# A change to a kernel

A Trainium2 kernel in raw Bass. Each change is traced through the code before it is run; then its result is given, and at the end why.

## The inputs

From the reference program:

~~~python
D_MODEL = 1024
BATCH = 1
SEQ = 512
DEPTH = 2
HEAD_DIM = 64
FOX_HEADS = 8
NSA_HEADS = 8
NSA_KV_HEADS = 2
NSA_GROUP = NSA_HEADS // NSA_KV_HEADS
CMP_BLOCK = 32
CMP_STRIDE = 16
CMP_HIDDEN = 4 * HEAD_DIM
SEL_BLOCK = 64
SEL_TOPK = 16
WINDOW = 512
Q_BLOCK = 128
ROPE_THETA = 500000.0
ROPE_DIM = HEAD_DIM // 4
D_FF = 4 * D_MODEL
RMS_EPS = 1e-6
FORGET_BIAS_INIT = 3.0
FORCE_SCORE = 1e6
NEG_BIG = -1e30
FOX_W = FOX_HEADS * HEAD_DIM
NSA_W = NSA_HEADS * HEAD_DIM
KV_W = NSA_KV_HEADS * HEAD_DIM
SPLITS = (FOX_W, FOX_W, FOX_W, FOX_HEADS, NSA_W, 6 * KV_W, 3 * NSA_HEADS, D_MODEL, D_MODEL)
D_IN = sum(SPLITS)
GRID_W = 64
ROPE_THETA_2 = 10000.0
EPS = 1e-6
PLE_DIM = 256
MLA_HEADS = 8
MLA_Q_LORA = 256
MLA_KV_LORA = 128
MLA_NOPE = 64
MLA_ROPE = 32
MLA_V = 64
GLA_HEADS = 4
GLA_DK = 64
GLA_DV = 128
GLA_GATE_RANK = 16
GLA_GATE_NORM = 16.0
GLA_CHUNK = 64
GQA_HEADS = 16
GQA_KV_HEADS = 4
GQA_HEAD_DIM = 64
N_EXPERTS = 16
EC_CAPACITY_FACTOR = 2
EXPERT_FF = 1024
def setup_inputs(seed=0):
    out = dict(first_inputs(seed))
    for name, value in second_inputs(seed + 1).items():
        if name != "x":
            out[name + "_2"] = value
    return out
def setup_inputs(seed=0):
    import zlib
    import numpy as np
    out = dict(_drawn_inputs(seed))
    spreads = {}
    factors = {'norm_mix': 5.205,
     'b_forget': 3.276,
     'cmp_pos': 8.0,
     'cmp_b1': 8.0,
     'cmp_b2': 6.051,
     'norm_mlp': 3.282,
     'mla_q_norm_2': 8.0,
     'mla_kv_norm_2': 8.0,
     'gla_gate_b_fwd_2': 8.0,
     'gla_gate_w_bwd_2': 3.178,
     'gla_gate_b_bwd_2': 8.0,
     'gla_norm_2': 8.0,
     'gqa_q_norm_2': 8.0,
     'gqa_k_norm_2': 8.0,
     'ple_gate_b_2': 8.0}
    for name, (base, spread) in spreads.items():
        noise = np.random.default_rng([zlib.crc32(name.encode()), seed]).standard_normal(out[name].shape)
        drawn = base * np.exp(spread * noise) if base else spread * noise
        out[name] = __import__('jax').numpy.asarray(drawn.astype(out[name].dtype))
    for name, factor in factors.items():
        out[name] = (out[name] * factor).astype(out[name].dtype)
    return out
~~~

## The kernel

This version passes the check below. Parts that the changes do not touch are left out, as marked.

~~~python
from contextlib import ExitStack, contextmanager
import itertools
import numpy as np
import concourse.bass as bass
from concourse import mybir
F32 = mybir.dt.float32
F32R = mybir.dt.float32r
U32 = mybir.dt.uint32
ALU = mybir.AluOpType
ACT = mybir.ActivationFunctionType
AX = mybir.AxisListType
P = 128
T = 512
TT = T // P
D = 1024
DC = D // P
BANK = 512
NB = 8
# ... lines 19 to 38 left out
GC = 64
# ... lines 40 to 46 left out
class Chain:
    def __init__(self, eng, sem, base=0):
        self.eng, self.sem, self.n = eng, sem, base
    def step(self, ins):
        ins.then_inc(self.sem, 1)
        self.n = self.n + 1
        return ins
    def wait(self):
        self.eng.wait_ge(self.sem, self.n)
    def link(self, ins):
        self.step(ins)
        self.wait()
# ... lines 59 to 67 left out
def stage(nc, label, names, clear=()):
    with ExitStack() as ctx:
        sems = {n: ctx.enter_context(nc.semaphore(f"{label}_{n}_{next(SERIAL)}")) for n in names.split()}
        with nc.Block() as block:
            yield block, Names(**sems)
        for run in runs_of(list(sems.values()) + list(clear)):
            nc.sync.sem_clear(run)
        nc.all_engine_barrier(sem_only=True)
# ... lines 76 to 100 left out
def out(rows, cols, mm, a=None, v=None, behind=0, run=None, bank=None, first=True, final=True, needs=None):
    return Names(rows=rows, cols=cols, mm=mm, a=a, v=v, behind=behind, run=run, bank=bank, first=first, final=final, needs=needs)
def tile(kc, n, load, outs, fence=False, raw=False):
    return Names(kc=kc, n=n, load=load, outs=outs, fence=fence, raw=raw)
def flips(C, src, dst, n=DC, loads=()):
    return Names(C=C, src=src, dst=dst, n=n, loads=list(loads), rms=None)
# ... lines 107 to 109 left out
    rows = norm_rows_of(ring)
    return Names(C=C, src=lambda i, j: rows[:, i, j * P:(j + 1) * P], dst=h, n=DC,
                 loads=[(gain, gain_dram.rearrange("(j p) -> p j", p=P))], rms=Names(gain=gain))
def beside(names, sp, pe, act, dve, pool, sp_after=()):
    return Names(names=names, sp=sp, pe=pe, act=act, dve=dve, pool=pool, sp_after=dict(sp_after))
def gemm(nc, label, ps, ring, tiles, pre=0, nxt=(), lead=None, also=(), side=None, banks=NB):
# ... lines 116 to 119 left out
    with ExitStack() as ctx:
# ... lines 121 to 133 left out
        last = [sum(len(os) for os in outs_of[:n + 1]) for n in range(len(tiles))]
# ... lines 135 to 141 left out
        parts = min(4, first)
# ... lines 143 to 149 left out
        bank = [k % banks if o.bank is None else o.bank for k, o in enumerate(outs)]
        before = [max((j for j in range(k) if bank[j] == bank[k] and (outs[j].a or outs[j].v)), default=None) for k in range(len(outs))]
        names = "out_done hi_done split evac_a evac_v chain_a chain_v loaded also flipped lead_hi lead_done"
        with stage(nc, label, f"{names} {side.names}" if side else names, clear=ready) as (block, s):
# ... lines 154 to 235 left out
            def _(act):
                chain = Chain(act, s.chain_a)
# ... lines 238 to 274 left out
            def _(dve):
                chain = Chain(dve, s.chain_v)
# ... lines 277 to 321 left out
    return out(rows, T, [m for j, k in enumerate(ks) for m in products(w[:, j, c0:c0 + rows], acts[:, k, :])], **evac)
def tm(w, acts, i, c0, cols, ks, **evac):
    return out(P, cols, [m for j, k in enumerate(ks) for m in products(acts[:, k, i * P:(i + 1) * P], w[:, j, c0:c0 + cols])], **evac)
def to(dst, eng, scale=1.0, func=ACT.Copy):
# ... lines 326 to 328 left out
def split_into(nc, label, jobs):
    with stage(nc, label, "hi_done done") as (block, s):
# ... lines 331 to 335 left out
        def _(dve):
            for n, (src, dst, scale) in enumerate(jobs):
                dve.wait_ge(s.hi_done, n + 1)
                if scale is None:
                    ins = dve.tensor_tensor(dst.lo, src, dst.hi.bitcast(F32), ALU.subtract)
                else:
                    ins = dve.scalar_tensor_tensor(dst.lo, src, scale, dst.hi.bitcast(F32), ALU.mult, ALU.subtract)
# ... lines 343 to 368 left out
def attention(nc, label, ps, C, groups, kind, oT, ring, nxt, cmp=None, scratch=None):
# ... lines 370 to 387 left out
    with ExitStack() as ctx:
# ... lines 389 to 402 left out
        with stage(nc, label, names) as (block, s):
# ... lines 404 to 416 left out
            def _(pe):
                def scores(u):
                    g, i = units[u]
                    n = keys(i)
                    if u >= 2:
                        pe.wait_ge(s.exped, 2 * (u - 1))
                    banks = [ps[:, S_BANK + 2 * (u % 2) + a, :] for a in range(2)]
                    more = []
                    for a in range(2):
                        if groups[g].bias:
                            more.append((a, *groups[g].bias(a, n), 0, n))
                    for a in range(2):
                        if kind == "causal":
                            more.append((a, C.ident_r[:, :], C.tri_neg[:, :], n - P, n))
                    for a in range(2):
                        q, k = groups[g].qk(a)
                        mm = pe.matmul(banks[a][:, 0:n], q[:, i * P:(i + 1) * P], k[:, 0:n], start=True, stop=not more)
                    if cmp and u == 0:
                        pe.wait_ge(s.sel_made, 1)
                    for j, (a, lhsT, rhs, lo, hi) in enumerate(more):
                        mm = pe.matmul(banks[a][:, lo:hi], lhsT, rhs, start=False, stop=(j >= len(more) - 2))
                    mm.then_inc(s.scored, 1)
# ... lines 439 to 449 left out
                def mix(g, kb):
                    opens = g == 0 or closes(g - 1)
                    if kb == 0:
                        landed(pe, TT * g + TT - 1)
                        if cmp and g == 0:
                            pe.wait_ge(s.c_copied, 2)
                        if opens and chunks_done[g] - closes(g) > 1:
                            pe.wait_ge(s.o_done, chunks_done[g] - closes(g) - 1)
                        if pieces[g]:
                            r = groups[g].cmp
                            for a in range(2):
                                mm = pe.matmul(ps[64 * a:64 * a + 64, bank_of(g), :], cmp.v[r, :], pcT[r, a, :], start=True, stop=False)
                            mm.then_inc(s.mixed, 1)
                    q0 = first_q(kb)
                    for a in range(2):
                        mm = pe.matmul(ps[64 * a:64 * a + 64, bank_of(g), q0:T], groups[g].v(a, kb), probsT[:, g % sets, a, kb, q0:T],
                                       start=(opens and kb == 0 and not pieces[g]), stop=(closes(g) and kb == TT - 1))
                    mm.then_inc(s.mixed, 1)
# ... lines 468 to 499 left out
            def _(act):
                def exponentials(u):
# ... lines 502 to 508 left out
                    for a in range(2):
                        act.activation(probs[:, u % (LAG + 1), a, 0:n], ps[:, S_BANK + 2 * (u % 2) + a, 0:n], ACT.Exp,
                                       bias=top[:, u % 8, a:a + 1], accum_out=total[:, u % 8, a:a + 1],
                                       scale=groups[g].sharp(i)[:, a:a + 1] if groups[g].sharp else 1.0).then_inc(s.exped, 1)
# ... lines 513 to 520 left out
                def keep(g):
                    if closes(g):
                        act.wait_ge(s.mixed, mixed_by[g])
                        act.activation(oT.hi[:, groups[g].chunk, :], ps[:, bank_of(g), :], ACT.Copy).then_inc(s.o_hi, 1)
# ... lines 525 to 555 left out
            def _(dve):
# ... lines 557 to 580 left out
                def keep(g):
                    if closes(g):
                        c = groups[g].chunk
                        dve.wait_ge(s.o_hi, chunks_done[g])
                        dve.tensor_tensor(oT.lo[:, c, :], ps[:, bank_of(g), :], oT.hi[:, c, :].bitcast(F32), ALU.subtract).then_inc(s.o_done, 1)
                v = pc[:, :, :, :, :].rearrange("p a i r n -> p (a i r) n") if cmp else None
                for step in range(nu + LAG + 2 + TT):
# ... lines 588 to 603 left out
                    if cmp and step == C_SCORES + 2:
# ... lines 605 to 610 left out
                        for a in range(2):
                            ins = dve.tensor_tensor(r[:, a], r[:, a], cmp.gate[:, a], ALU.mult)
# ... lines 613 to 620 left out
    act_chain.link(act.activation(t, t, ACT.Exp, scale=-1.0))
    act.activation(t, t, ACT.Ln, bias=1.0).then_inc(dve_ready, 1)
# ... lines 623 to 632 left out
def block1_layer(nc, ps, ring, C, x, I, l, pre, nxt):
    with ExitStack() as ctx:
# ... lines 635 to 640 left out
        with ExitStack() as c2:
# ... lines 642 to 688 left out
            with ExitStack() as c3:
# ... lines 690 to 692 left out
                groups = []
                for c in range(4):
                    groups.append(Names(chunk=c, qk=lambda a, c=c: (qa[rows(a), c, :], ka[rows(a), c, :]),
                                        v=lambda a, kb, c=c: va[:, kb, 128 * c + 64 * a:128 * c + 64 * a + 64],
                                        bias=lambda a, n, c=c: (sel[:, 2 * c + a, :], negc[:, 0:n]), gate=None, cmp=None, sharp=None))
                for c in range(4):
                    for b, kk in ((1, ksd), (2, kwd)):
                        groups.append(Names(chunk=4 + c, qk=lambda a, c=c, kk=kk: (qb[rows(a), c, :], kk[rows(a), c // 2, :]),
                                            v=lambda a, kb, c=c, b=b: vsw[:, kb, (b - 1) * 128 + c // 2 * 64:(b - 1) * 128 + c // 2 * 64 + 64],
                                            bias=None, gate=lambda a, i, c=c, b=b: g[:, i, 6 * c + 3 * a + b:6 * c + 3 * a + b + 1],
# ... lines 703 to 706 left out
        with ExitStack() as c2:
            mixed = pair(nc, c2, "mixed", [P, DC, T])
# ... lines 709 to 741 left out
def mix_tiles(I, l, sga, sgb):
# ... lines 743 to 745 left out
    def second(j):
        def v(e, p, st):
            mixed = mixed_of[0]
# ... lines 749 to 759 left out
def residual_tiles(w, actT, chunks, add, row0=0, needs=None, pairwise=False):
    held, quarters = [], chunks // 4
    def piece(w, c, i, q, **more):
        return out(P, 512, [m for j in range(4) for m in products(actT[:, 4 * q + j, i * P:(i + 1) * P], w[:, j, :])],
                   bank=4 * c + i, first=(q == 0), needs=needs(q) if needs and c == 0 and i == 0 else None, **more)
# ... lines 765 to 784 left out
def rms_beside(C, ring, x, junk, front, back):
    rows, st = norm_rows_of(ring), C.norm_st
    SUMS, BIAS, STD = 0, 2, 3
    def square(c, i):
        def go(act, s):
            act.wait_ge(s.evac_v, s.done_v[(front if c == 0 else back) + i])
            act.activation(junk(c, i), x[:, i, 512 * c:512 * c + 512], ACT.Square, accum_out=st[:, SUMS + c, i:i + 1]).then_inc(s.n_squared, 1)
            if c == 1:
                act.wait_ge(s.n_squared, TT + i + 1)
                act.wait_ge(s.n_bias, 1)
                act.activation(st[:, STD, i:i + 1], st[:, SUMS + 1, i:i + 1], ACT.Sqrt, scale=1.0 / D, bias=st[:, BIAS, i:i + 1]).then_inc(s.n_std, 1)
# ... lines 796 to 799 left out
    def scale(*tokens):
        def go(dve, s):
            for i in tokens:
                dve.wait_ge(s.n_std, i + 1)
                dve.reciprocal(C.rstd[:, i:i + 1], st[:, STD, i:i + 1]).then_inc(s.n_rstd, 1)
# ... lines 805 to 809 left out
def first_rows(nc, C, x, ring, nxt):
    rows, st = norm_rows_of(ring), C.norm_st
    with stage(nc, "n0", "squared std rstd scaled") as (block, s):
# ... lines 813 to 816 left out
        def _(act):
            for i in range(TT):
                act.activation(rows[:, i, :], x[:, i, :], ACT.Square, accum_out=st[:, 0, i:i + 1]).then_inc(s.squared, 1)
                act.wait_ge(s.squared, i + 1)
                act.activation(st[:, 1, i:i + 1], st[:, 0, i:i + 1], ACT.Sqrt, scale=1.0 / D, bias=C.eps[:, :]).then_inc(s.std, 1)
        @block.vector
        def _(dve):
            for i in range(TT):
                dve.wait_ge(s.std, i + 1)
                dve.reciprocal(C.rstd[:, i:i + 1], st[:, 1, i:i + 1]).then_inc(s.rstd, 1)
                dve.wait_ge(s.rstd, i + 1)
                dve.tensor_scalar(rows[:, i, :], x[:, i, :], C.rstd[:, i:i + 1], None, ALU.mult).then_inc(s.scaled, 1)
def final_norm_beside(C, x, grow, gain_dram, at):
    def sp(sp, s):
        sp.dma_start(grow[:, :], gain_dram.rearrange("(a n) -> a n", a=1).broadcast_to([P, D])).then_inc(s.n_gain, 16)
    def scale(i):
# ... lines 833 to 837 left out
def layer_norm_beside(nc, ctx, C, x, gain_dram, bias_dram, label):
    FRONT, BACK = 4, 10
    rows = ctx.enter_context(sbuf(nc, f"{label}_rows", [P, 2, D], F32))
    stats = ctx.enter_context(sbuf(nc, f"{label}_stats", [P, TT, 2, 6], F32))
    st = ctx.enter_context(sbuf(nc, f"{label}_st", [P, TT, 4], F32))
    def sp(sp, s):
        for n, dram in enumerate((gain_dram, bias_dram)):
            sp.dma_start(rows[:, n, :], dram.rearrange("(a n) -> a n", a=1).broadcast_to([P, D])).then_inc(s.l_rows, 16)
# ... lines 846 to 854 left out
    def finish(dve, s, i):
# ... lines 856 to 860 left out
        dve.reciprocal(st[:, i, 3:4], st[:, i, 2:3]).then_inc(s.l_less, 1)
        dve.wait_ge(s.l_less, 2 * i + 2)
        dve.scalar_tensor_tensor(d, d, st[:, i, 3:4], rows[:, 1, :], ALU.mult, ALU.add).then_inc(s.l_done, 1)
    def row(i, both=True):
# ... lines 865 to 868 left out
    def deviation(i):
        def go(act, s):
            act.wait_ge(s.l_moments, i + 1)
            act.activation(st[:, i, 2:3], st[:, i, 1:2], ACT.Sqrt, bias=C.eps[:, :]).then_inc(s.l_std, 1)
# ... lines 873 to 875 left out
def compress_tables(nc, ctx, I, l, b1):
    def sb(name, shape):
        return ctx.enter_context(sbuf(nc, name, shape, F32))
    cols = sb("ccols", [P, 32])
# ... lines 880 to 882 left out
    rows = [(t.fb, I["b_forget"][l].rearrange("(h a) -> h a", a=1))]
# ... lines 884 to 911 left out
def prepare_beside(ps, C, I, fg, g, kvc, negc, rotated, sga, sgb, tail, small, small_loads):
# ... lines 913 to 928 left out
    def load_small(sp, s):
        for dst, src in loads:
            sp.dma_start(dst, src).then_inc(s.small_in, 16)
# ... lines 932 to 959 left out
    def pool(pool, s):
        pool.memset(tmp, 0.0).then_inc(s.r_zeroed, 1)
        pool.memset(ones, 1.0).then_inc(s.zeroed, 1)
        pool.memset(h_tm, 0.0).then_inc(s.zeroed, 1)
        pool.memset(negc[:, :].bitcast(F32), 0.0).then_inc(s.zeroed, 1)
        pool.memset(kcmp, 0.0).then_inc(s.zeroed, 1)
        pool.memset(vcmp, 0.0).then_inc(s.zeroed, 1)
# ... lines 967 to 977 left out
    def blocks_ready(pe, s):
        pe.wait_ge(s.blocks, 1)
        pe.wait_ge(s.small_in, 16 * len(loads))
    def gelu_ready(act, s):
        act.wait_ge(s.zeroed, 5)
# ... lines 983 to 1004 left out
    def forget(act, s):
        c = Chain(act, s.f_chain_a)
        act.wait_ge(s.small_in, 16 * len(loads))
# ... lines 1008 to 1015 left out
    def keep_keys(act, s):
        act.wait_ge(s.k_done, 1)
        act.wait_ge(s.zeroed, 5)
        act.activation(kcmp[:, :, 0:N_CMP], ps[:, K_BANK, 0:2 * N_CMP].rearrange("p (g n) -> p g n", g=2), ACT.Identity, bias=b2k).then_inc(s.k_kept, 1)
    def forget_done(act, s):
        act.wait_ge(s.f_done, 1)
    def make_blocks(dve, s):
        dve.wait_ge(s.small_in, 16 * len(loads))
        dve.wait_ge(s.evac_a, s.done_a[OUT_BLOCKS])
        dve.wait_ge(s.evac_v, s.done_v[OUT_BLOCKS])
        for a in range(2):
            for n in range(2):
                v = kvc[:, 2 * a + n, :].rearrange("p (m t two) -> p t m two", t=8, two=2)
                for half in range(2):
                    ins = dve.tensor_tensor(blk[:, a, 8 * half:8 * half + 8, n * N_CMP:(n + 1) * N_CMP], v[:, :, half:half + N_CMP, 0],
                                            pos[:, a, 8 * half:8 * half + 8].unsqueeze(2).broadcast_to([P, 8, N_CMP]), ALU.add)
        ins.then_inc(s.blocks, 1)
    def sum_logs(dve, s):
# ... lines 1034 to 1039 left out
        dve.wait_ge(s.zeroed, 5)
# ... lines 1041 to 1043 left out
    def keep_values(dve, s):
        dve.wait_ge(s.v_done, 1)
        dve.wait_ge(s.zeroed, 5)
        for n in range(4):
            ins = dve.tensor_tensor(vcmp[32 * n:32 * n + N_CMP, :], ps[0:N_CMP, V_BANK, n // 2 * HD:(n // 2 + 1) * HD], b2v[0:N_CMP, :], ALU.add)
# ... lines 1049 to 1061 left out
    side.update(kcmp=kcmp, vcmp=vcmp, h_tm=h_tm, blk=blk, b1=b1)
    return side
def sums_norm(nc, label, ps, C, jobs, add, back, ring=None, nxt=()):
    n_jobs, m = len(jobs), back.shape[0]
    with ExitStack() as ctx:
# ... lines 1067 to 1069 left out
        with stage(nc, label, "squared ones_ready summed std inverse split spread scaled") as (block, s):
# ... lines 1071 to 1075 left out
            def _(act):
                for n, (x, _) in enumerate(jobs):
                    if n >= 4:
                        act.wait_ge(s.summed, n - 3)
                    act.activation(sq[:, n % 4, :], x, ACT.Square).then_inc(s.squared, 1)
                act.activation(back_r[:, :, :], back, ACT.Copy).then_inc(s.ones_ready, 1)
                act.wait_ge(s.summed, n_jobs)
                act.activation(r[:, 0, :], ps[0:m, 0, :], ACT.Sqrt, bias=C.eps[0:m, :]).then_inc(s.std, 1)
            @block.vector
            def _(dve):
                dve.wait_ge(s.std, 1)
                dve.reciprocal(r[:, 1, :], r[:, 0, :]).then_inc(s.inverse, 1)
                dve.wait_ge(s.inverse, 1)
                dve.tensor_copy(rs.hi[:, :], r[:, 1, :]).then_inc(s.inverse, 1)
                dve.wait_ge(s.inverse, 2)
                dve.tensor_tensor(rs.lo[:, :], r[:, 1, :], rs.hi[:, :].bitcast(F32), ALU.subtract).then_inc(s.split, 1)
                for n, (x, gain) in enumerate(jobs):
                    dve.wait_ge(s.spread, n + 1)
                    dve.scalar_tensor_tensor(x, x, gain, ps[:, 1 + n % 7, :], ALU.mult, ALU.mult).then_inc(s.scaled, 1)
            @block.tensor
            def _(pe):
# ... lines 1097 to 1101 left out
                for n in range(n_jobs):
                    if n >= 7:
                        pe.wait_ge(s.scaled, n - 6)
                    pe.matmul(ps[:, 1 + n % 7, :], back_r[:, n, :], rs.hi[:, :], start=True, stop=False)
                    pe.matmul(ps[:, 1 + n % 7, :], back_r[:, n, :], rs.lo[:, :], start=False, stop=True).then_inc(s.spread, 1)
def even_beside(nc, ctx, ps, C, I, x, ring, n_split, cq, ckv, cs, gq, gk, lr, og, gains, add, back):
# ... lines 1108 to 1114 left out
    tot, dec = sb("tot", [P, 2, 2, T // GC]), sb("dec", [P, 2, 2, T // GC])
# ... lines 1116 to 1124 left out
    squares = [first_ex[:, 0, :], first_ex[:, 1, :], spare[:, 3, :]]
# ... lines 1126 to 1130 left out
    qg = [la[:, 0:2, :], gq]
    kg = [la[:, 2:4, :], gk]
    def sp(sp, s):
        sp.dma_start(grow[:, :], I["norm_final"].rearrange("(a n) -> a n", a=1).broadcast_to([P, D])).then_inc(s.n_gain, 16)
# ... lines 1135 to 1142 left out
    def square_queries(act, s):
# ... lines 1144 to 1146 left out
        act.activation(squares[0], chunks[0], ACT.Square).then_inc(s.e_squared, 1)
        act.wait_ge(s.evac_v, s.done_v[1])
        act.activation(squares[1], chunks[1], ACT.Square).then_inc(s.e_squared, 1)
    def square_keys(act, s):
        act.wait_ge(s.evac_a, s.done_a[2])
        act.activation(squares[2], chunks[2], ACT.Square).then_inc(s.e_squared, 1)
    def gate(act, s, c, d):
        act.wait_ge(s.e_z, at(c, d) + 1)
        act.activation(la[:, at(c, d), :], ps[:, SUM_BANK + (at(c, d) + 1) % 4, :], ACT.Identity, bias=gb[:, d, c:c + 1]).then_inc(s.e_gate, 1)
    def sums_and_gates(pe, s):
        pe.wait_ge(s.e_tables, landed)
        for n in range(3):
            pe.wait_ge(s.e_squared, n + 1)
            pe.matmul(ps[0:2, SUM_BANK, :], add[:, n, :], squares[n], start=(n == 0), stop=(n == 2)).then_inc(s.e_summed, 1)
# ... lines 1161 to 1166 left out
    def roots_and_gates(act, s):
        act.wait_ge(s.e_summed, 3)
        act.activation(roots[:, 0, :], ps[0:2, SUM_BANK, :], ACT.Sqrt, bias=C.eps[0:2, :]).then_inc(s.e_std, 1)
        for n in range(3):
            gate(act, s, n // 2, n % 2)
    def sigmoids(act, s):
# ... lines 1173 to 1176 left out
        act.activation(spare[:, :, :], spare[:, :, :], ACT.Exp, scale=-1.0).then_inc(s.e_log, 1)
        act.wait_ge(s.e_log, 2)
        for n in range(4):
            act.activation(spare[:, n, :], spare[:, n, :], ACT.Ln, bias=1.0).then_inc(s.e_log, 1)
    def inverses(dve, s):
        dve.wait_ge(s.e_std, 1)
        dve.reciprocal(roots[:, 1, :], roots[:, 0, :]).then_inc(s.e_inverse, 1)
# ... lines 1184 to 1194 left out
    def scale(dve, s):
        for n, chunk in enumerate(chunks):
            dve.wait_ge(s.e_spread, n + 1)
            dve.scalar_tensor_tensor(chunk, chunk, gains[:, n:n + 1], ps[:, SPREAD_BANK + n, :], ALU.mult, ALU.mult).then_inc(s.e_scaled, 1)
    def round_chunks(act, s):
        act.wait_ge(s.e_scaled, 3)
        for n, chunk in enumerate(chunks):
            act.activation(cs.hi[:, n, :], chunk, ACT.Copy).then_inc(s.e_hi, 1)
    def rest_of_chunks(dve, s):
        for n, chunk in enumerate(chunks):
            dve.wait_ge(s.e_hi, n + 1)
            dve.tensor_tensor(cs.lo[:, n, :], chunk, cs.hi[:, n, :].bitcast(F32), ALU.subtract).then_inc(s.e_lo, 1)
    def logs(dve, s):
        ch = Chain(dve, s.e_chain)
        for n in range(4):
            dve.wait_ge(s.e_log, 3 + n)
            ch.link(dve.scalar_tensor_tensor(la[:, n, :], la[:, n, :], 0.0, spare[:, n, :], ALU.min, ALU.subtract))
            ch.link(dve.tensor_scalar(la[:, n, :], la[:, n, :], 1.0 / 16.0, None, ALU.mult))
    def scans(dve, s):
        ch = Chain(dve, s.e_chain, 8)
        for n in range(4):
            ch.step(dve.tensor_tensor_scan(cum[:, n, :], reset[:, :], la[:, n, :], 0.0, ALU.mult, ALU.add))
    def totals(dve, s):
        ch = Chain(dve, s.e_chain, 12)
        ch.wait()
        ch.link(dve.tensor_copy(tot[:, :, :, :].rearrange("p c d n -> p (c d) n"), cum[:, :, GC - 1::GC]))
        for c in range(2):
            ch.link(dve.tensor_tensor(la[:, at(c, 1), :], la[:, at(c, 1), :], cum[:, at(c, 1), :], ALU.subtract))
            v = "p (n m) -> p n m"
            ch.link(dve.tensor_tensor(cum[:, at(c, 1), :].rearrange(v, m=GC), la[:, at(c, 1), :].rearrange(v, m=GC),
                                      tot[:, c, 1, :].unsqueeze(2).broadcast_to([P, T // GC, GC]), ALU.add))
    def left_over(dve, s):
        for n, (c, d) in enumerate(jobs):
            v3 = "p (n m) -> p n m"
            dve.tensor_tensor(spare[:, n, :].rearrange(v3, m=GC), tot[:, c, d, :].unsqueeze(2).broadcast_to([P, T // GC, GC]),
                              cum[:, at(c, d), :].rearrange(v3, m=GC), ALU.subtract).then_inc(s.e_left, 1)
    def decays(act, s):
        act.wait_ge(s.e_left, 1)
        act.activation(dec[:, :, :, :], tot[:, :, :, :], ACT.Exp).then_inc(s.e_dec, 1)
    def exponentials(*ns):
        def go(act, s):
            if ns[0] == 0:
                decays(act, s)
            for n in ns:
# ... lines 1239 to 1246 left out
                act.activation(ex[n % 2][:, 1, :], cum[:, at(c, d), :], ACT.Exp, scale=-1.0).then_inc(s.e_exped, 1)
                act.activation(spare[:, n, :], spare[:, n, :], ACT.Exp).then_inc(s.e_exped, 1)
        return go
    def mix(*ns):
        def go(dve, s):
            for n in ns:
                c, d = jobs[n]
                dve.wait_ge(s.e_exped, 3 * n + 3)
                if n == 0:
                    dve.wait_ge(s.evac_a, s.done_a[6])
                    dve.wait_ge(s.evac_v, s.done_v[7])
                dve.tensor_tensor(spare[:, n, :], gk[:, c, :], spare[:, n, :], ALU.mult)
                dve.tensor_tensor(qg[d][:, c, :], gq[:, c, :], ex[n % 2][:, 0, :], ALU.mult)
                dve.tensor_tensor(kg[d][:, c, :], gk[:, c, :], ex[n % 2][:, 1, :], ALU.mult).then_inc(s.e_mixed, 1)
        return go
# ... lines 1262 to 1271 left out
            act.wait_ge(s.e_flipped, n + 1)
            act.activation(cum[:, at(*jobs[n]), :], ps[:, FLIP_BANK + n, :], ACT.Copy).then_inc(s.e_kept, 1)
        return go
    def keep_v(n):
        def go(dve, s):
            dve.wait_ge(s.e_flipped, n + 1)
            dve.tensor_copy(cum[:, at(*jobs[n]), :], ps[:, FLIP_BANK + n, :])
        return go
    def then(*parts):
        def go(eng, s):
            for part in parts:
                part(eng, s)
        return go
    def pool(pool, s):
        for n in range(LAST - RING + 1, LAST + 1):
            pool.wait_ge(s.split, n_split(n))
            pool.memset(ring.slots[:, n % RING, :], 0.0)
    names = ("n_gain n_x e_tables e_ones e_squared e_summed e_std e_inverse e_split e_spread e_scaled e_hi e_lo e_z e_gate e_log e_chain e_left "
             "e_dec e_exped e_mixed e_flipped e_kept")
    side = beside(names, sp,
                  {5: sums_and_gates, 7: last_gate, 8: spread, 21: flip(0, 1), 23: flip(2, 3)},
                  {3: square_queries, 4: square_keys, 6: roots_and_gates, 7: sigmoids, 10: round_chunks, 15: exponentials(0, 1), 17: exponentials(2, 3),
                   22: keep_a(0), 24: keep_a(2)},
                  {2: final_norm(0), 3: final_norm(1), 4: final_norm(2), 5: final_norm(3), 7: inverses, 9: scale, 10: logs, 11: scans,
                   13: totals, 14: then(rest_of_chunks, left_over), 16: mix(0), 17: mix(1), 19: mix(2), 20: mix(3),
                   22: keep_v(1), 24: keep_v(3)},
                  pool, {3: load_tables})
    side.update(qg=qg, kg=kg, kut=cum[:, :, :].rearrange("p (c d) t -> p c d t", c=2), dec=dec)
    return side
def gla(nc, ps, ring, C, I, G, v, r, og, nxt):
    nch = T // GC
    with ExitStack() as ctx:
        def sb(name, shape, dt=F32):
            return ctx.enter_context(sbuf(nc, name, shape, dt))
        qg, kg, kut, dec = G.qg, G.kg, G.kut, G.dec
        st = ring.slots[:, :, :].rearrange("p (a b) (n e) -> p a b n e", a=2, n=nch)
# ... lines 1308 to 1322 stand in the diff
            def _(pool):
# ... lines 1324 to 1409 stand in the diff
    return [tile(DC, 256, lambda slot: [(slot, W(w_in, DC, E["cq"], 256))], None),
            tile(DC, 192, lambda slot: [(slot[:, :, 0:160], W(w_in, DC, E["ckv"], 160)), (slot[:, :, 160:192], W(w_in, DC, E["lr"], 32))], None)]
def mla_tiles(w_uq, w_ukv, cs, late):
    sc = 96 ** -0.5
    def two_heads(dst, c, eng):
        def a(e, p, st):
            e.activation(dst[0:HD, 2 * c, :], p[0:HD], ACT.Copy)
            return e.activation(dst[0:HD, 2 * c + 1, :], p[HD:P], ACT.Copy)
        def v(e, p, st):
            e.tensor_copy(dst[0:HD, 2 * c, :], p[0:HD])
            return e.tensor_copy(dst[0:HD, 2 * c + 1, :], p[HD:P])
        return dict(a=a) if eng == "A" else dict(v=v)
    def scaled_heads(dst, c):
        def a(e, p, st):
            e.activation(dst[0:HD, 2 * c, :], p[0:HD], ACT.Copy, scale=sc)
            return e.activation(dst[0:HD, 2 * c + 1, :], p[HD:P], ACT.Copy, scale=sc)
        return dict(a=a)
    def by_part(w, kc, order):
        def load(slot):
            moves = []
            for k in range(kc):
                src, c = w[k * P:(k + 1) * P, :].rearrange("p (h e) -> p h e", h=8), 0
                for a, b in order:
                    moves.append((slot[:, k, c:c + 8 * (b - a)].rearrange("p (h e) -> p h e", h=8), src[:, :, a:b]))
                    c += 8 * (b - a)
            return moves
        return load
    def queries(w):
        qh, _, _, turned = late
        return ([fm(w, cs, P * g, P, range(2), **to(turned[:, g, :], "AV"[g], sc)) for g in range(2)]
                + [fm(w, cs, 256 + P * c, P, range(2), **scaled_heads(qh, c)) for c in range(4)])
    def keys_and_values(w):
        _, kh, vm, _ = late
        return ([fm(w, cs[:, 2:3, :], P * c, P, range(1), **two_heads(kh, c, "AV"[c % 2])) for c in range(4)]
                + [out(P, 512, products(cs[:, 2, i * P:(i + 1) * P], w[:, 0, 512:1024]), **to(vm[:, i, :], "VA"[i % 2])) for i in range(TT)])
# ... lines 1445 to 1447 left out
def ropes_beside(nc, ctx, ps, qh, kh, kx, turned, perm, cos, sin):
    tmp = ctx.enter_context(sbuf(nc, "turn_tmp", [P, 3, T], F32))
    rope_rows = slice(HD, 96)
# ... lines 1451 to 1466 left out
    def turn_queries(g):
        def go(dve, s):
# ... lines 1469 to 1472 left out
            for a in range(4):
                rows = slice(32 * a, 32 * a + 32)
# ... lines 1475 to 1484 left out
def even_mixer(nc, outer, ps, ring, C, I, x, mixT, og, nxt):
    w_in, w_uq, w_ukv = I["w_in_even_2"][0], I["w_uq_2"][0], I["w_ukv_2"][0]
    E = EVEN
    with ExitStack() as ctx:
# ... lines 1489 to 1493 left out
        with ExitStack() as c2:
# ... lines 1495 to 1499 left out
            with ExitStack() as c3:
                h = pair(nc, c3, "xT_e", [P, DC, T])
                def tokens(c0, dst):
                    return tile(DC, 256, lambda slot: [(slot, W(w_in, DC, c0, 256))],
                                lambda w: [tm(w, h, i, 0, 256, range(DC), **to(dst[:, i, :], "AV"[i % 2])) for i in range(TT)])
                def features(c0, dst, scale=1.0):
                    return tile(DC, 256, lambda slot: [(slot, W(w_in, DC, c0, 256))],
                                lambda w: [fm(w, h, 128 * j, P, range(DC), **to(dst[:, j, :], "AV"[j], scale)) for j in range(2)])
                tiles = [
                    features(E["cq"], cq),
                    tile(DC, 192, even_tiles(I)[1].load,
                         lambda w: [fm(w, h, 0, P, range(DC), **to(ckv[:, 0, :], "A")),
# ... lines 1512 to 1528 left out
        groups = [Names(chunk=c, qk=lambda a, c=c: (qh[:, 2 * c + a, :], kh[:, 2 * c + a, :]),
                        v=lambda a, kb, c=c: vm[:, kb, HD * (2 * c + a):HD * (2 * c + a) + HD], bias=None, gate=None, cmp=None, sharp=None) for c in range(4)]
        attention(nc, "mla", ps, C, groups, "full", mixT, ring, nxt)
# ... lines 1532 to 1534 left out
def odd_mixer(nc, ps, ring, C, I, x, mixT, nxt):
    w_in = I["w_in_odd_2"][0]
    with ExitStack() as ctx:
# ... lines 1538 to 1562 left out
        groups = [Names(chunk=c, qk=lambda a, c=c: (q[rows(a), c, :], k[rows(a), c // 2, :]),
# ... lines 1564 to 1567 left out
def heads_beside(nc, ctx, ps, C, I, q, k, rq):
# ... lines 1569 to 1572 left out
    before = [sum(x.shape[1] for x, _ in turning[:n]) for n in range(len(turning) + 1)]
# ... lines 1574 to 1578 left out
    gn = [I[n][0].rearrange("(d a) -> d a", a=1) for n in ("gqa_q_norm_2", "gqa_k_norm_2")]
# ... lines 1580 to 1612 left out
    def square_keys(act, s):
# ... lines 1614 to 1617 left out
        for m in range(4):
            act.activation(sq[:, m, :], k[:, m, :], ACT.Square).then_inc(s.n_squared, 1)
# ... lines 1620 to 1644 left out
    def root_keys(act, s):
        act.wait_ge(s.n_summed, 1)
        act.activation(rk[:, :, :], k_sums, ACT.Sqrt, scale=1.0 / HD, bias=C.eps[:, :]).then_inc(s.n_std, 1)
    def root_queries(g):
        def go(act, s):
            act.wait_ge(s.n_summed, g + 2)
            act.activation(rq[:, :, 4 * g:4 * g + 4], q_sums[g % 2][:, :, 4 * g:4 * g + 4], ACT.Sqrt, bias=ones[:, 2:3]).then_inc(s.n_std, 1)
        return go
    def invert_keys(dve, s):
        dve.wait_ge(s.n_std, 1)
        dve.reciprocal(rk[:, :, :], rk[:, :, :]).then_inc(s.n_inverse, 1)
    def invert_queries(g):
        def go(dve, s):
            dve.wait_ge(s.n_std, g + 2)
            dve.reciprocal(rq[:, :, 4 * g:4 * g + 4], rq[:, :, 4 * g:4 * g + 4]).then_inc(s.n_inverse, 1)
# ... lines 1660 to 1717 left out
    side.update(query=query)
    return side
ROUTE_A, ROUTE_B = 6, 7
def route_beside(nc, ctx, ps, C, x, xT, pt, pT, pb, I, iota, pos, aff_s, xs, E, i):
# ... lines 1722 to 1813 left out
    def softmax(dve, s):
# ... lines 1815 to 1820 left out
        dve.tensor_tensor(lg[:, :, :], lg[:, :, :], mx[:, 0, :].unsqueeze(2).broadcast_to(tri), ALU.subtract).then_inc(s.less_max, 1)
# ... lines 1822 to 1824 left out
        dve.tensor_tensor(aff[:, :, :], lg[:, :, :], mx[:, 2, :].unsqueeze(2).broadcast_to(tri), ALU.mult).then_inc(s.aff_done, 1)
# ... lines 1826 to 1880 left out
def experts(nc, ps, ring, C, w1, w3, w2, x, xs, iota, pos, aff_s, E, i, gain, bias, store=None, nxt=()):
    order = (w1, w3, w2)
# ... lines 1883 to 1888 left out
    with ExitStack() as ctx:
# ... lines 1890 to 1896 left out
        rows, y, st = sb("ln2_rows", [P, 2, D]), sb("ln2_y", [P, TT, D]), sb("ln2_st", [P, 5, TT])
# ... lines 1898 to 1915 left out
        def last(it):
            return isinstance(it, int) and it == turns - 1
        names = "tiles_done pos_staged aff_staged selected sel_flipped selT_done weighed g_done gathered xe_done silu hid_done flipped hidT_done ye_hi ye_done scattered added n_rows n_sum n_mean n_squares n_std n_rstd n_less n_done stored"
        with stage(nc, f"ex{i}", names, clear=ready) as (block, s):
# ... lines 1920 to 1922 left out
            def _(sp):
# ... lines 1924 to 1936 left out
                for n, dram in enumerate((gain, bias)):
                    sp.dma_start(rows[:, n, :], dram.rearrange("(a n) -> a n", a=1).broadcast_to([P, D])).then_inc(s.n_rows, 16)
# ... lines 1939 to 1963 left out
            def _(pe):
# ... lines 1965 to 1988 left out
                def turn(it):
                    for m in range(pairs):
# ... lines 1991 to 1993 left out
                        if m == W2_PAIR:
                            if not last(it):
                                pe.wait_ge(s.selected, it + 1)
                                pe.wait_ge(s.silu, it + 1)
# ... lines 1998 to 2041 left out
            def _(act):
# ... lines 2043 to 2046 left out
                def turn(it):
# ... lines 2048 to 2050 left out
                    act.activation(gate[:, :, :], ps[:, H1_BANK:H1_BANK + 2, :], ACT.Silu).then_inc(s.silu, 1)
# ... lines 2052 to 2059 left out
                    act.activation(ye.hi[:, :], ps[:, Y_BANK:Y_BANK + 2, :].rearrange("p b n -> p (b n)"), ACT.Copy,
                                   scale=g_now[:, :]).then_inc(s.ye_hi, 1)
# ... lines 2062 to 2066 left out
                for t in range(TT):
# ... lines 2068 to 2070 left out
                    act.activation(junk[:, t, :], x[:, t, :], ACT.Square, bias=col(LESS_MEAN, t), accum_out=col(SQUARES, t)).then_inc(s.n_squares, 1)
                    act.wait_ge(s.n_squares, t + 1)
                    act.activation(col(STD, t), col(SQUARES, t), ACT.Sqrt, scale=1.0 / D, bias=C.eps[:, :]).then_inc(s.n_std, 1)
            @block.vector
            def _(dve):
# ... lines 2076 to 2078 left out
                def add(count, n, bank=None):
                    dve.wait_ge(s.scattered, count)
                    d = x[:, n // 2, 512 * (n % 2):512 * (n % 2) + 512]
                    dve.tensor_tensor(d, d, ps[:, TR_BANK + n % 2 if bank is None else bank, :], ALU.add).then_inc(s.added, 1)
                def turn(it):
# ... lines 2084 to 2093 left out
                    dve.wait_ge(s.silu, it + 1)
# ... lines 2095 to 2127 left out
def ple_tiles(I, i, xT, pT, pb, C, x, pg):
    def gate(w, n, t):
        cols = slice(256 * n, 256 * n + 256)
# ... lines 2131 to 2133 left out
    def embed(w, hf, t):
        cols = slice(512 * hf, 512 * hf + 512)
# ... lines 2136 to 2140 left out
        return out(P, 512, [m for k in range(2) for m in products(pT[0][:, k, t * P:(t + 1) * P], w[:, k, cols])], v=v)
# ... lines 2142 to 2179 left out
def build(nc, I, result, sizes=None):
# ... lines 2181 to 2183 left out
        ps = ctx.enter_context(nc.psum_tensor("ps", [P, NB, BANK], F32))
# ... lines 2185 to 2187 left out
        C = Names(ident=sb("ident", [P, P]), ones=sb("ones", [P, P]), cmp_row=columns[:, 0:1], eps=columns[:, 1:2], rstd=columns[:, 4:8],
                  norm_st=columns[:, 8:24].rearrange("p (a t) -> p a t", a=4),
                  **{n: ctx.enter_context(sbuf(nc, n, shape, F32R)) for n, shape in
                     (("ident_r", [P, P]), ("tri_neg", [P, P]), ("cmp_neg", [P, TT, 32]))})
# ... lines 2192 to 2231 left out
    for n, rot, rows, starts, size in ((2, 32, list(range(16)) * 8, (0, 32, 64, 96), P), (3, 64, list(range(32)) * 4, (0, 64), P)):
# ... lines 2233 to 2244 left out
        add = np.zeros((P, len(row_of), m), np.float32)
# ... lines 2246 to 2266 left out
~~~

## The check

Each version is built for the chip and then run in the instruction-level simulator with its race detector on. The run must end, and the outputs must be finite and agree with the reference within bounds. A version can fail by a data race, a semaphore race, a deadlock, NaN or inf, wrong values, a read of memory that it has not written, or a refusal by the build. The simulator fills memory that was never written with NaN and refuses most reads of bytes that still belong to an earlier tile. The race detector takes semaphore waits and drains, with what follows from them, as order. Queue order serves between TensorE's matmuls and transposes, except in the row-tile case below; on another engine it does not order a compute instruction's write after an earlier compute instruction's read, whatever the distance. It also counts as data races, when nothing orders them, two engines on one PSUM bank and 32-partition quadrant, reads included; two matmuls from different row tiles of one tiling mode into one bank and quadrant; and two Pool instructions in which different Q7 cores both read or both write the same 16 partitions, the cores being counted from each operand's start partition. A wait on an engine's compute instruction covers its earlier compute instructions. Most reads of SBUF or PSUM bytes last written under another tensor's name are refused, padding included.

## Change 1, to the kernel above

~~~diff
--- before.py
+++ after.py
@@ -1308,15 +1308,22 @@
         att = sb("att", [P, 2, 2, 2 * P])
         mask = sb("gmask", [P, 2, 2, 2 * P])
         gn, sg, sm = sb("gnorm", [P, P]), sb("gsq", [P, TT, 512]), sb("gsm", [P, 3, TT, 4])
-        with stage(nc, "gs", "small_in zeroed grown updated scored masked out_done squares reduced std chain silu chain_p") as (block, s):
-            order = [[(n, n + 1) for n in range(nch - 1)], [(n, n - 1) for n in range(nch - 1, 0, -1)]]
+        S_BANK_G, O_BANK_G = 2, 4
+        groups = [(i, d) for i in range(TT) for d in range(2)]
+        order = [[(n, n + 1) for n in range(nch - 1)], [(n, n - 1) for n in range(nch - 1, 0, -1)]]
+        updates = [(step, d, c) for step in range(nch - 1) for d in range(2) for c in range(2)]
+        def grown_at(m):
+            return ps[:, m // 2 % 2, 256 * (m % 2):256 * (m % 2) + 256]
+        def group_behind(m):
+            return m // 3 if m % 3 == 2 and m // 3 < len(groups) else None
+        with stage(nc, "gs", "small_in zeroed grown updated scored masked mixed out_done squares reduced std inverse scaled silu") as (block, s):
             @block.sync
             def _(sp):
                 with nc.allow_non_contiguous_dma("small tables"):
-                    sp.dma_start(gn[:, :], I["gla_norm_2"][0].rearrange("(a n) -> a n", a=1).broadcast_to([P, P])).then_inc(s.small_in, 16)
                     for d in range(2):
                         for h in range(4):
                             sp.dma_start(mask[:, d, h % 2, h // 2 * P:(h // 2 + 1) * P], I["c_gmask"][d]).then_inc(s.small_in, 16)
+                    sp.dma_start(gn[:, :], I["gla_norm_2"][0].rearrange("(a n) -> a n", a=1).broadcast_to([P, P])).then_inc(s.small_in, 16)
                 sp.wait_ge(s.out_done, TT)
                 ring.prefetch(sp, nxt)
             @block.gpsimd
@@ -1324,86 +1331,90 @@
                 pool.memset(att[:, :, :, :], 0.0).then_inc(s.zeroed, 1)
             @block.tensor
             def _(pe):
-                m = 0
-                for step in range(nch - 1):
-                    for d in range(2):
-                        n, _ = order[d][step]
+                def scores(g):
+                    i, d = groups[g]
+                    if g:
+                        pe.wait_ge(s.masked, g)
+                    for h in range(4):
+                        rows = slice(64 * (h % 2), 64 * (h % 2) + 64)
+                        mm = pe.matmul(ps[:, S_BANK_G + h % 2, h // 2 * P:(h // 2 + 1) * P],
+                                       kg[d][rows, h // 2, i * P:(i + 1) * P], qg[d][rows, h // 2, i * P:(i + 1) * P], start=True, stop=True)
+                    mm.then_inc(s.scored, 1)
+                def mix(g):
+                    i, d = groups[g]
+                    pe.wait_ge(s.masked, g + 1)
+                    for h in range(4):
+                        mm = pe.matmul(ps[:, O_BANK_G + i, h * P:(h + 1) * P], att[:, d, h % 2, h // 2 * P:(h // 2 + 1) * P],
+                                       v[:, i, h * P:(h + 1) * P], start=(h == 0 and d == 0), stop=False, skip_group_check=True)
+                    mm.then_inc(s.mixed, 1)
+                def states(i):
+                    parts = [(n, c, d) for n in (2 * i, 2 * i + 1) for c in range(2) for d in range(2) if (d, n) not in ((0, 0), (1, nch - 1))]
+                    for n, c, d in parts:
                         b = (n % 2) * GC
-                        for c in range(2):
-                            if m >= NB:
-                                pe.wait_ge(s.updated, m - NB + 1)
-                            pe.matmul(ps[:, m % NB, 0:256], kut[b:b + GC, c, d, n // 2 * P:(n // 2 + 1) * P],
-                                      v[b:b + GC, n // 2, c * 256:(c + 1) * 256], start=True, stop=True).then_inc(s.grown, 1)
-                            m += 1
-                pe.wait_ge(s.updated, m)
-                def scores(i):
-                    for d in range(2):
-                        if i > 0:
-                            pe.wait_ge(s.masked, 2 * (i - 1) + d + 1)
-                        for h in range(4):
-                            rows = slice(64 * (h % 2), 64 * (h % 2) + 64)
-                            mm = pe.matmul(ps[:, 2 * d + h % 2, h // 2 * P:(h // 2 + 1) * P], kg[d][rows, h // 2, i * P:(i + 1) * P],
-                                           qg[d][rows, h // 2, i * P:(i + 1) * P], start=True, stop=True)
-                        mm.then_inc(s.scored, 1)
+                        mm = pe.matmul(ps[b:b + GC, O_BANK_G + i, c * 256:(c + 1) * 256], qg[d][:, c, n * GC:(n + 1) * GC],
+                                       st[:, d, c, n, :], start=False, stop=((n, c, d) == parts[-1]), skip_group_check=True)
+                    mm.then_inc(s.out_done, 1)
+                for m, (step, d, c) in enumerate(updates):
+                    n, _ = order[d][step]
+                    b = (n % 2) * GC
+                    if m >= 4:
+                        pe.wait_ge(s.updated, m - 3)
+                    pe.matmul(grown_at(m), kut[b:b + GC, c, d, n // 2 * P:(n // 2 + 1) * P],
+                              v[b:b + GC, n // 2, c * 256:(c + 1) * 256], start=True, stop=True).then_inc(s.grown, 1)
+                    g = group_behind(m)
+                    if g is not None:
+                        scores(g)
+                        if g:
+                            mix(g - 1)
+                mix(len(groups) - 1)
+                pe.wait_ge(s.updated, len(updates))
                 for i in range(TT):
-                    scores(i)
-                    pe.wait_ge(s.masked, 2 * i + 2)
-                    o = ps[:, 4 + i, :]
-                    for h in range(4):
-                        for d in range(2):
-                            pe.matmul(o[:, h * P:(h + 1) * P], att[:, d, h % 2, h // 2 * P:(h // 2 + 1) * P], v[:, i, h * P:(h + 1) * P],
-                                      start=(h == 0 and d == 0), stop=False, skip_group_check=True)
-                    for n in (2 * i, 2 * i + 1):
-                        b = (n % 2) * GC
-                        for c in range(2):
-                            for d in range(2):
-                                mm = pe.matmul(o[b:b + GC, c * 256:(c + 1) * 256], qg[d][:, c, n * GC:(n + 1) * GC],
-                                               st[:, d, c, n, :], start=False, stop=(n % 2 == 1 and c == 1 and d == 1), skip_group_check=True)
-                    mm.then_inc(s.out_done, 1)
+                    states(i)
             @block.scalar
             def _(act):
                 act.activation(r[:, :, :], r[:, :, :], ACT.Silu).then_inc(s.silu, 1)
                 for i in range(TT):
                     act.wait_ge(s.out_done, i + 1)
-                    act.activation(sg[:, i, :], ps[:, 4 + i, :], ACT.Square).then_inc(s.squares, 1)
-                act.wait_ge(s.reduced, 1)
-                act.activation(sm[:, 1, :, :], sm[:, 0, :, :], ACT.Sqrt, scale=1.0 / 128, bias=C.eps[:, :]).then_inc(s.std, 1)
+                    act.activation(sg[:, i, :], ps[:, O_BANK_G + i, :], ACT.Square).then_inc(s.squares, 1)
+                    act.wait_ge(s.reduced, i + 1)
+                    act.activation(sm[:, 1, i, :], sm[:, 0, i, :], ACT.Sqrt, scale=1.0 / 128, bias=C.eps[:, :]).then_inc(s.std, 1)
             @block.vector
             def _(dve):
-                ch = Chain(dve, s.chain)
-                m = 0
-                for step in range(nch - 1):
-                    for d in range(2):
-                        n, to = order[d][step]
-                        for c in range(2):
-                            dve.wait_ge(s.grown, m + 1)
-                            if step:
-                                dve.wait_ge(s.updated, m - 3)
-                            for a in range(2):
-                                rows, cols = slice(64 * a, 64 * a + 64), slice(128 * a, 128 * a + 128)
-                                last = dve.scalar_tensor_tensor(st[rows, d, c, to, cols], st[rows, d, c, n, cols],
-                                                                dec[rows, c, d, n:n + 1], ps[rows, m % NB, cols], ALU.mult, ALU.add)
-                            last.then_inc(s.updated, 1)
-                            m += 1
-                dve.wait_ge(s.zeroed, 1)
-                dve.wait_ge(s.small_in, 16 * 9)
+                def keep(g):
+                    i, d = groups[g]
+                    if g == 0:
+                        dve.wait_ge(s.zeroed, 1)
+                        dve.wait_ge(s.small_in, 16 * 9)
+                    dve.wait_ge(s.scored, g + 1)
+                    if g >= 2:
+                        dve.wait_ge(s.mixed, g - 1)
+                    dve.copy_predicated(att[:, d, :, :], mask[:, d, :, :].bitcast(U32),
+                                        ps[:, S_BANK_G:S_BANK_G + 2, 0:256]).then_inc(s.masked, 1)
+                for m, (step, d, c) in enumerate(updates):
+                    n, to = order[d][step]
+                    dve.wait_ge(s.grown, m + 1)
+                    if step:
+                        dve.wait_ge(s.updated, m - 3)
+                    for a in range(2):
+                        rows, cols = slice(64 * a, 64 * a + 64), slice(128 * a, 128 * a + 128)
+                        last = dve.scalar_tensor_tensor(st[rows, d, c, to, cols], st[rows, d, c, n, cols],
+                                                        dec[rows, c, d, n:n + 1], grown_at(m)[rows, cols], ALU.mult, ALU.add)
+                    last.then_inc(s.updated, 1)
+                    g = group_behind(m)
+                    if g is not None:
+                        keep(g)
+                dve.wait_ge(s.silu, 1)
                 for i in range(TT):
-                    for d in range(2):
-                        dve.wait_ge(s.scored, 2 * i + d + 1)
-                        if i:
-                            dve.wait_ge(s.out_done, i)
-                        dve.copy_predicated(att[:, d, :, :], mask[:, d, :, :].bitcast(U32),
-                                            ps[:, 2 * d:2 * d + 2, 0:256]).then_inc(s.masked, 1)
-                dve.wait_ge(s.squares, TT)
-                dve.tensor_reduce(sm[:, 0, :, :], sg[:, :, :].rearrange("p i (h e) -> p i h e", h=4), AX.X, ALU.add).then_inc(s.reduced, 1)
-                dve.wait_ge(s.std, 1)
-                dve.wait_ge(s.silu, 1)
-                ch.link(dve.reciprocal(sm[:, 2, :, :], sm[:, 1, :, :]))
-                for i in range(TT):
+                    dve.wait_ge(s.squares, i + 1)
+                    dve.tensor_reduce(sm[:, 0, i, :], sg[:, i, :].rearrange("p (h e) -> p h e", h=4), AX.X, ALU.add).then_inc(s.reduced, 1)
+                    dve.wait_ge(s.std, i + 1)
+                    dve.reciprocal(sm[:, 2, i, :], sm[:, 1, i, :]).then_inc(s.inverse, 1)
+                    dve.wait_ge(s.inverse, i + 1)
                     for h in range(4):
-                        dve.scalar_tensor_tensor(sg[:, i, h * P:(h + 1) * P], ps[:, 4 + i, h * P:(h + 1) * P], sm[:, 2, i, h:h + 1],
-                                                 gn[:, :], ALU.mult, ALU.mult)
-                    ch.link(dve.tensor_copy(sm[:, 0, i, 0:1], sm[:, 2, i, 0:1]))
+                        last = dve.scalar_tensor_tensor(sg[:, i, h * P:(h + 1) * P], ps[:, O_BANK_G + i, h * P:(h + 1) * P], sm[:, 2, i, h:h + 1],
+                                                        gn[:, :], ALU.mult, ALU.mult)
+                    last.then_inc(s.scaled, 1)
+                    dve.wait_ge(s.scaled, i + 1)
                     dve.tensor_tensor(og[:, i, :], sg[:, i, :], r[:, i, :], ALU.mult)
 def even_tiles(I):
     w_in, E = I["w_in_even_2"][0], EVEN
~~~

### Trace

Step 1. The hunks in order.
- Names: `S_BANK_G, O_BANK_G = 2, 4`; eight `groups`; `order` moved out; `updates` with 7·2·2 = 28 entries. `grown_at(m)` places state growth in PSUM banks 0 and 1, two 256-column halves each. Semaphores `mixed`, `inverse`, `scaled` replace `chain` and `chain_p`.
- SP: the `gn` load moves behind the eight mask loads.
- PE: scores and mixes are woven between growth matmuls; `states(i)` comes last; two trivial (zero-state) products are dropped.
- ACT: squares and Sqrt run per token block.
- DVE: updates read `grown_at(m)`; `keep(g)` is woven in; the norm tail runs per block with `inverse` and `scaled`.

Step 2. SP. Eight mask DMAs plus one for `gn` give 9 · 16 = 144. DVE waits `small_in, 16 * 9`, the full sum, so the order among the DMAs is immaterial. `gn` is read only in the tail, after that wait. Nothing is wrong here.

Step 3. Can the woven order deadlock? `group_behind(m)` yields g = 0 at m=2, 1 at m=5, and 7 at m=23.
- At m=2 PE issues `scores(0)` with no wait; DVE runs `keep(0)` after update 2, waits `scored` 1, and raises `masked` to 1.
- At m=3 PE has no growth wait. At m=4 it waits `updated` 1; at m=5, `updated` 2. Then `scores(1)` waits `masked` 1 and `mix(0)` also waits `masked` 1.
- DVE `keep(1)` waits `scored` 2. `keep(2)` at m=8 waits `mixed` 1, raised by `mix(0)`, which PE issued at m=5.
- Middle trip m=14, g=4: growth waits `updated` 11, scores waits `masked` 4 (from `keep(3)` at m=11), and `mix(3)` follows. DVE `keep(4)` waits `mixed` 3, from `mix(2)` at m=11.
- Last: m=23 issues `scores(7)`, `mix(6)`; m=27 waits `updated` 24; `mix(7)` waits `masked` 8, then PE waits `updated` 28.
Every wait has a provider issued earlier, so no cycle forms.

Step 4. Growth banks. `ps[:, m // 2 % 2, 256 * (m % 2):256 * (m % 2) + 256]` gives:
- m=0: bank 0, columns 0–255
- m=1: bank 0, columns 256–511
- m=2: bank 1, low half
- m=3: bank 1, high half
- m=4: bank 0, low half
The removed code used `m % NB`, a bank of its own for each update in flight.

Question: may PE write one half while DVE reads the other? PE's only growth wait is `if m >= 4: pe.wait_ge(s.updated, m - 3)`, so matmul 1 waits for nothing. DVE's update 0 waits `dve.wait_ge(s.grown, m + 1)`, that is 1, which matmul 0 meets. It then reads `grown_at(0)[rows, cols]` from bank 0 on rows 0–63 and then 64–127. Matmul 1 writes bank 0 over all 128 partitions. No semaphore places it before or after that read: DVE has not waited for `grown` 2, and PE has not waited for `updated` 1. The columns are disjoint, but the Trainium skill's PSUM page says collisions go by bank and 32-partition quadrant, disjoint columns included. The race check counts this pair. The first bank conflict is here, on the very first update.

Step 5. Does the same recur later? Matmul 4 waits `updated` 1 and writes bank 0 low, while update 1 may still read bank 0 high. In a middle trip, matmul 14 waits `updated` 11 (updates 0–10 finished) and writes bank 1 low, while update 11 reads `grown_at(11)`, bank 1 high. At the end, matmul 26 waits `updated` 23 and writes bank 1 low, while update 23 reads bank 1 high. The fault repeats all through the loop.

Step 6. PE against PE on those banks. Matmuls 0 and 1 use n=0, b=0, so rows 0–63. Matmul 4 uses step 1, d=0, n=1, b=64, so rows 64–127, into bank 0. Its wait, `updated` 1, follows only from `grown` 1; matmul 1's completion is not covered. Two row tiles therefore write one bank and its quadrants without a wait, and queue order does not serve across row tiles of one tiling mode there. This is a second conflict of the same class.

Step 7. Score banks. Heads 0 and 2 use rows 0–63 in bank 2, heads 1 and 3 rows 64–127 in bank 3: one row tile per bank. `scores(g)` waits `masked` g, after the predicated copy of group g-1 read both banks. That holds.

Step 8. `att`. `keep(g)` rewrites `att[:, d]`, last read by `mix(g-2)`, whose increment makes `mixed` g-1; the wait asks for exactly that. `mix(g)` waits `masked` g+1. The Pool memset is covered by `zeroed` 1. The operands are an SBUF mask, a PSUM source and an SBUF destination, as in the removed call.

Step 9. Accumulation bits. In bank 4+i the first matmul, d=0 h=0, has start set and clears the bank's bits; h=1..3 overwrite their columns, d=1 adds, and `states(i)` adds. Other groups' starts fall in other banks. For i=0 the states omit (d=0, n=0), for i=3 (d=1, n=7), the chain-initial states from which `order` starts. Their zero comes from the Pool memset of ring slots in the earlier stage, so dropping them changes no value. For i=3 `parts[-1]` is (7, 1, 0), which carries the stop.

Step 10. `st`. Update m reads the state written by update m-4, completed at `updated` m-3, which is the wait. The states read after `updated` 28. `ring.prefetch` waits `out_done` 4, after those reads.

Step 11. Tail. DVE reduces after `squares` i+1; ACT roots after `reduced` i+1; the reciprocal follows `std` i+1; the scaling waits `inverse` i+1; the product waits `scaled` i+1 and earlier `silu` 1. ACT's read of bank 4+i precedes DVE's through `squares`. PE's work for block i+1 goes to another bank. Each link is closed.

Step 12. Weighing. Waits, flags and values all hold together. The packed growth banks do not: PE matmul 1 and DVE update 0 touch bank 0 with nothing ordering them, whatever the timing, and the row-tile clash of matmuls 1 and 4 follows. The expected outcome is a data race report at the first growth updates.

Verdict before the run: it fails with a data race (chance of passing: 4 in 100).

### Result

The version failed with a data race.

~~~text
PsumBankConflict: PSUM bank conflict (core 0): DVE READ(ps) and the earlier PE WRITE(ps) both use PSUM bank 0, partitions 0-31, and nothing orders them: the earlier instruction is PE instruction #8081 and engine DVE is only synchronized with PE instructions through #8080.
Prior Instruction I-14130 :  PE Matmult out=[dt.float32@ps_set+256:[[4096, 128], [1, 256]]] in=[dt.float32@gv_302_set+256:[[2048, 64], [1, 256]], dt.float32@cum_311_set+1024:[[2048, 64], [1, 128]]] start_tensor_calc=True stop_tensor_calc=True tile_size=(64, 128) tile_position=(0, 0)  update:S[gs_grown_361]++1
Current Instruction I-14311 : DVE TensorScalarPtr wait:S[gs_grown_361]>=1 out=[dt.float32@w_ring_0_set+256:[[8192, 64], [1, 128]]] in=[dt.float32@w_ring_0_set:[[8192, 64], [1, 128]], dt.float32@dec_313_set:[[32, 64], [1, 1]], dt.float32@ps_set:[[4096, 64], [1, 128]]] op0=AluOpType.mult reverse0=False op1=AluOpType.add reverse1=False apply_transpose=False is_tensor_scalar_addr=False is_scalar_tensor_tensor=True is_tensor_tensor_scan=False negate_second_output=False 
~~~

## Trying a fix

Step 4 found this. PE #8081, I-14130, is growth matmul 1 writing bank 0 from column 256; DVE I-14311 is update 0, which waits `gs_grown` 1 and so knows PE only through #8080. Steps 5 and 6's later cases need the same cure: one update per bank, matmul m behind update m-2.

~~~diff
--- before.py
+++ after.py
@@ -1314,5 +1314,5 @@
         updates = [(step, d, c) for step in range(nch - 1) for d in range(2) for c in range(2)]
         def grown_at(m):
-            return ps[:, m // 2 % 2, 256 * (m % 2):256 * (m % 2) + 256]
+            return ps[:, m % 2, 0:256]
         def group_behind(m):
             return m // 3 if m % 3 == 2 and m // 3 < len(groups) else None
@@ -1358,6 +1358,6 @@
                     n, _ = order[d][step]
                     b = (n % 2) * GC
-                    if m >= 4:
-                        pe.wait_ge(s.updated, m - 3)
+                    if m >= 2:
+                        pe.wait_ge(s.updated, m - 1)
                     pe.matmul(grown_at(m), kut[b:b + GC, c, d, n // 2 * P:(n // 2 + 1) * P],
                               v[b:b + GC, n // 2, c * 256:(c + 1) * 256], start=True, stop=True).then_inc(s.grown, 1)
~~~

Matmul m shares its bank only with m-2, and `updated` m-1 means that update m-2 has read it; that also orders the two row tiles. The tighter wait could deadlock: matmul 3g+5 needs update 3g+3, which stands behind `keep(g)`, but `scores(g)` and `mix(g-2)` were issued by matmul 3g+2, so it cannot close a cycle. Scores and outputs keep banks 2 to 7. What remains is a fault that the first report hid. Chance of passing: 90 in 100.

The patched version passed the check.

The pass confirms that one update per bank behind `updated` m-1 clears the race in the simulator; the patched version was not run on a chip. It cures the fault, giving up the packed halves and PE's lead of up to four growth matmuls, now two. No run tested the row-tile clash alone. The forecast's "shares its bank only with m-2" is false: all updates of one parity share it, and earlier ones are covered by the same wait.

## Why change 1 failed

Two engines may not use one PSUM bank and 32-partition quadrant unordered, disjoint columns included; the check's text and the Trainium skill's PSUM page agree. Before the change, `m % NB` and `pe.wait_ge(s.updated, m - NB + 1)` gave each update in flight its own bank. The page gives measured collisions, with error 1004 and mostly wrong data for the reader. A chip would be harmed whenever the accesses overlap.

The trace in hindsight. The forecast before the run was right, and by the real cause. Step 4 decided it with the exact pair. Step 5's repeats (14 against 11, 26 against 23) recount correctly; no run reported them.

Step 1 is false in "two trivial (zero-state) products are dropped". The test `(d, n) not in ((0, 0), (1, nch - 1))` sits inside the loop over `c`, so four matmuls go, two for each of the two states.

Step 6's row-tile clash of matmuls 1 and 4 holds in the code, but no run showed it. The patched version lacks it: matmul 1 now writes bank 1 and matmul 4 bank 0, and matmul 4 waits for update 2, which had waited for matmuls 0 to 2. The pass supports steps 7 to 11, whose lines it keeps, step 10's `dve.wait_ge(s.updated, m - 3)` included, in the simulator. Step 3's finding that no cycle forms carries over to the tighter wait, since the run ended.

To carry over. When PSUM results share a bank, check by bank and quadrant, not columns, that every matmul into it and every other engine's access to it are ordered one way or the other: the access waits for the matmul, or the matmul waits for the access. Two matmuls from different row tiles of one tiling mode into one bank and quadrant need such an order too.
